# A change to a kernel

A Trainium2 kernel in Tile for eight cores. Each change is traced through the code before it is run; then its result is given, and at the end why.

## The inputs

From the reference program:

~~~python
D_MODEL = 2048
BATCH = 1
SEQ = 512
DEPTH = 1
N_MIXERS = 3
D_INNER = D_MODEL
DIFF_HEADS = 8
DIFF_QK_DIM = D_INNER // (2 * DIFF_HEADS)
DIFF_V_DIM = 2 * DIFF_QK_DIM
MOBA_HEADS = 16
MOBA_HEAD_DIM = D_INNER // MOBA_HEADS
MOBA_BLOCK = 256
MOBA_TOPK = 3
MOBA_Q_CHUNK = 32
FOX_HEADS = 16
FOX_HEAD_DIM = D_INNER // FOX_HEADS
FORGET_W_SCALE = 0.1
FORGET_B_MIN = 2.0
FORGET_B_MAX = 5.0
REL_BUCKETS = 32
REL_MAX_DIST = 128
REL_HEADS = 16
Q_BLOCK = 128
LN_EPS = 1e-5
RMS_EPS = 1e-5
NEG = -1e30
DN_ALPHA = (2.0 * DEPTH) ** 0.25
DN_BETA = (8.0 * DEPTH) ** -0.25
kernel_name = "hybrid_diff_moba_fox_deepnorm"
~~~

## The kernel

This version passes the check below.

~~~python
import math
import ml_dtypes
import numpy as np
import concourse.bass as bass
from concourse import mybir
from concourse.libnrt import PhysicalAddress, get_dma_mask_from_physical, logical_to_physical_core_id
from concourse.masks import make_identity
ACT = mybir.ActivationFunctionType
ALU = mybir.AluOpType
BF = mybir.dt.bfloat16
U16 = mybir.dt.uint16
F32 = mybir.dt.float32
PSUM = bass.MemoryType.PSUM
GROUPS = [list(range(8))]
ALPHA = 2.0 ** 0.25
LAM_INIT = 0.8 - 0.6 * math.exp(0.0)
EPS = 1e-5
NEG = -1e30
def input_shard_spec():
    a = ("core_a", "core_b", "hbm")
    spec = {"rel_bias": (None, a)}
    for i in (1, 2, 3):
        spec[f"w_in_{i}"] = (a, None)
        spec[f"w_out_{i}"] = (a, None)
    return spec
def _bucket_onehot():
    m = np.arange(640)
    n = 511 - m
    nf = np.maximum(n, 1).astype(np.float32)
    large = 16 + (np.log(nf / np.float32(16)) / np.float32(math.log(128 / 16)) * np.float32(16)).astype(np.int32)
    bucket = np.where(n < 16, np.maximum(n, 0), np.minimum(large, 31))
    hot = np.zeros((33, 640), np.float32)
    hot[bucket, m] = 1.0
    hot[:32, n < 0] = 0.0
    hot[32, n < 0] = NEG
    return hot.astype(ml_dtypes.bfloat16)
class Schedule:
    def __init__(self):
        self.ops = []
    def add(self, name, eng, dur, deps, fn, prio):
        self.ops.append([name, eng, dur, deps, fn, prio, None])
        return self.ops[-1]
    def emit(self):
        free, todo = {}, list(self.ops)
        placed = []
        while todo:
            best = None
            for o in todo:
                if any(d[6] is None for d, _ in o[3]):
                    continue
                ready = max([d[6] + lat for d, lat in o[3]], default=0.0)
                start = max(ready, free.get(o[1], 0.0))
                key = (round(start, 4), o[5])
                if best is None or key < best[0]:
                    best = (key, start, o)
            _, start, o = best
            o[6] = start + o[2]
            free[o[1]] = o[6]
            todo.remove(o)
            placed.append((start, len(placed), o))
        for _, _, o in sorted(placed, key=lambda p: p[:2]):
            if o[4] is not None:
                o[4]()
        return placed
def kernel(tc, ins, outs):
    nc = tc.nc
    x, w_in, w_out, out = ins["x"], ins["w_in_0"], ins["w_out_0"], outs[0]
    ET = mybir.EngineType
    with (
        tc.tile_pool(name="sb", bufs=1) as sb,
        tc.tile_pool(name="wk", bufs=2) as wk,
        tc.tile_pool(name="ps", bufs=1, space=PSUM) as ps,
        tc.tile_pool(name="dr", bufs=1, space=bass.MemoryType.DRAM) as dr,
        tc.manual_schedule(engines={ET.PE, ET.Activation, ET.DVE, ET.Pool, ET.SP}),
    ):
        every = [sb.tile([128, 8, 256], BF, name=f"every{i}") for i in range(4)]
        rows = [sb.tile([128, 8, 256], BF, name=f"rows{i}") for i in range(4)]
        stats = [sb.tile([128, 8, 6], F32, name=f"stats{i}") for i in range(4)]
        xTr = [sb.tile([128, 8, 256], BF, name=f"xTr{j}") for j in range(3)]
        shared = [t[:] for t in every + rows + stats + xTr]
        with tc.collective(replica_groups=GROUPS, shared_outs=shared, sems=16) as cc:
            def gather(dst, src, sem):
                inc = cc.remote_dma_broadcast_einops(
                    dst[:], src, remote_sem=cc.sems[sem], repeat="R p f -> S p R f", local_sem=cc.sems[15]
                )
                cc.wait_inc(cc.sems[sem], inc, acquire=[dst[:]])
                sent.append(src)
            def to_first(dst, src, sem, last):
                sent.append(src)
                for arm in tc.SwitchCoreId([ET.Pool], n=256):
                    rank = arm.logical % 8
                    chip = arm.logical - rank
                    cores = [logical_to_physical_core_id(chip + r, arm.node_id_4) for r in range(8)]
                    masks = [get_dma_mask_from_physical(c, cores[0]) for c in cores]
                    to = PhysicalAddress.from_phys(cores[0], node_id=arm.node_id_4)
                    assert cores[rank] == int(arm) % 128 and to.rid == arm.pa.rid
                    cc.remote_dma(
                        dst[:, rank, :], src, remote_sem=cc.sems[sem], pid=to.pnc, routing_id=to.rid,
                        dma_engine_mask=masks[rank], local_sem=cc.sems[15],
                    )
                    if last:
                        done = 11 * nc.gpsimd.remote_dma_broadcast_local_sem_inc + 4 * masks[rank].bit_count()
                        assert len(sent) == 15
                        cc.wait_inc(cc.sems[15], done, acquire_for_writing=sent, block_collective=True)
                    if rank == 0:
                        cc.wait_inc(cc.sems[sem], sum(m.bit_count() for m in masks), acquire=[dst[:]])
            def store(i, p0, p1, behind):
                for arm in tc.SwitchCoreId([ET.SP], n=256):
                    if arm.logical % 8 == 0:
                        dma = nc.sync.dma_start(
                            out=out[0, i * 128 + p0 : i * 128 + p1, :], in_=rows[i][p0:p1].rearrange("p a b -> p (a b)")
                        )
                        if behind is not None:
                            tc.add_manual_dep(
                                dma.ins, behind.ins.name,
                                mybir.DependencyInfo(mybir.DependencyClass.Sync, mybir.DependencyReason.DATA),
                                reason="keep this core's sends ahead of its stores",
                            )
            sent = []
            _body(tc, nc, ins, x, w_in, w_out, out, sb, wk, ps, dr, every, rows, stats, xTr, gather, to_first, store)
def _body(tc, nc, ins, x, w_in, w_out, out, sb, wk, ps, dr, every, rows, stats, xTr, gather, to_first, store):
    xv = x[0].rearrange("(b p) d -> p b d", p=128)
    NL = 4
    korder = [0, 1, 2, 3] + [NL + 3 * m + j for j in range(3) for m in range(4)]
    ident = sb.tile([128, 128], BF, name="ident")
    make_identity(nc, ident[:])
    warm = sb.tile([128, 512], BF, name="warm")
    nc.vector.memset(warm[:], 0.0)
    nhalf = sb.tile([128, 1], F32, name="nhalf")
    nc.vector.memset(nhalf[:], -0.5)
    epst = sb.tile([128, 1], F32, name="epst")
    nc.vector.memset(epst[:], EPS)
    ones = sb.tile([128, 128], F32, name="ones")
    nc.vector.memset(ones[:], 1.0)
    tabl = sb.tile([33, 2, 128], BF, name="tabl")
    nc.vector.memset(tabl[:], 1.0)
    xn = [sb.tile([128, 4, 256], BF, name=f"xn{c}") for c in range(NL // 2)]
    xo = sb.tile([128, 2, 384], BF, name="xo")
    wqk = [sb.tile([128, 2, 256], BF, name=f"wqk{kt}") for kt in range(16)]
    wv = [sb.tile([128, 2, 256], BF, name=f"wv{c}") for c in range(8)]
    wz = [sb.tile([128, 2, 256], BF, name=f"wz{c}") for c in range(8)]
    wo = sb.tile([128, 16, 256], BF, name="wo")
    lamv = sb.tile([128, 4], BF, name="lamv")
    subg = sb.tile([128, 2], BF, name="subg")
    xres = sb.tile([128, 4, 256], BF, name="xres")
    lng = sb.tile([128, 256], BF, name="lng")
    lnb = sb.tile([128, 256], BF, name="lnb")
    def load_wqk(kt):
        src = w_in[kt * 128 : (kt + 1) * 128, 0:4096].rearrange("p (c n) -> p c n", c=2)
        nc.sync.dma_start(out=wqk[kt][:], in_=src[:, :, bass.ds(col, 256)])
    def load_w2(dst, c, base):
        src = w_in[c * 256 : (c + 1) * 256, base : base + 2048].rearrange("(a p) n -> p a n", p=128)
        nc.sync.dma_start(out=dst[c][:], in_=src[:, :, bass.ds(col, 256)])
    def load_x(c, eng):
        eng.dma_start(out=xn[c][:], in_=xv[:, :, c * 256 : (c + 1) * 256])
    load_x(0, nc.scalar)
    pid = nc.sync.partition_id()
    col = nc.sync.snap(pid * 256)
    half = nc.sync.snap(pid % 2)
    rowx = nc.sync.snap(half * 256)
    colx = nc.sync.snap((pid // 2) * 384 + NL * 128)
    load_wqk(0)
    nc.sync.dma_start(
        out=xo[:], in_=x[0][bass.ds(rowx, 256), bass.ds(colx, 384)].rearrange("(b p) d -> p b d", p=128)
    )
    load_wqk(1)
    load_x(1, nc.sync)
    for kt in korder[2:]:
        load_wqk(kt)
    hot_d = nc.inline_tensor(_bucket_onehot(), name="bucket_onehot")
    hot = sb.tile([33, 640], BF, name="hot")
    nc.gpsimd.dma_start(out=hot[:], in_=hot_d[:])
    table = sb.tile([32, 2], BF, name="table")
    nc.gpsimd.dma_start(out=table[:], in_=ins["rel_bias"][:, :])
    for k, nm in enumerate(("lam_q1_0", "lam_k1_0", "lam_q2_0", "lam_k2_0")):
        nc.gpsimd.dma_start(out=lamv[:, k : k + 1], in_=ins[nm][:].rearrange("(p o) -> p o", o=1))
    nc.gpsimd.dma_start(out=subg[:], in_=ins["subln_g_0"][:].rearrange("(j p) -> p j", p=128))
    for c in range(8):
        load_w2(wv, c, 4096)
    for c in range(8):
        load_w2(wz, c, 6144)
    wov = w_out[:, :].rearrange("(k p) n -> p k n", p=128)
    for c in range(4):
        nc.sync.dma_start(out=wo[:, 4 * c : 4 * c + 4, :], in_=wov[:, 4 * c : 4 * c + 4, bass.ds(col, 256)])
    nc.sync.dma_start(out=xres[:], in_=xv[:, :, bass.ds(col, 256)])
    nc.sync.dma_start(out=lng[:], in_=ins["ln_g_0"][bass.ds(col, 256)].partition_broadcast(128))
    nc.sync.dma_start(out=lnb[:], in_=ins["ln_b_0"][bass.ds(col, 256)].partition_broadcast(128))
    xTl = sb.tile([128, NL, 512], BF, name="xTl")
    acc = [ps.tile([128, 512], F32, name=f"acc{m}", tag=f"acc{m}") for m in range(4)]
    def xT(kt):
        if kt < NL:
            return xTl[:, kt, :]
        m, j = divmod(kt - NL, 3)
        return xTr[j][:, 2 * m : 2 * m + 2, :].rearrange("p h s -> p (h s)")
    def xTb(kt, i):
        if kt < NL:
            return xTl[:, kt, i * 128 : (i + 1) * 128]
        m, j = divmod(kt - NL, 3)
        return xTr[j][:, 2 * m + i // 2, (i % 2) * 128 : (i % 2) * 128 + 128]
    def big():
        return ps.tile([128, 512], F32, name="big", tag="big", bufs=2)
    def small(shape, dt):
        return ps.tile(shape, dt, name="small", tag="small", bufs=2)
    def transpose_x(dst, blocks, eng):
        pt = ps.tile([128, 512], BF, name="pxt", tag=("big", "small")[eng], bufs=2)
        for b, src in enumerate(blocks):
            nc.tensor.transpose(pt[:, b * 128 : (b + 1) * 128], src, ident[:])
        n = 128 * len(blocks)
        (nc.vector.tensor_copy if eng == 0 else nc.scalar.copy)(out=dst, in_=pt[:, 0:n])
    def qk_proj(kt):
        for m in range(4):
            nc.tensor.matmul(
                acc[m][:], wqk[kt][:, m // 2, (m % 2) * 128 : (m % 2) * 128 + 128], xT(kt),
                start=(kt == 0), stop=(kt == korder[15]),
            )
    def local_x(kt):
        lo = (kt % 2) * 128
        transpose_x(xTl[:, kt, :], [xn[kt // 2][:, b, lo : lo + 128] for b in range(4)], kt % 2)
    pw = small([128, 512], F32)
    for _ in range(5):
        nc.tensor.matmul(pw[:], warm[:, 0:128], warm[:], start=True, stop=True)
    local_x(0)
    local_x(1)
    for j in range(3):
        xTo = sb.tile([128, 256], BF, name=f"xTo{j}")
        transpose_x(xTo[:], [xo[:, b, j * 128 : (j + 1) * 128] for b in range(2)], j % 2)
        gather(xTr[j], xTo[:], 12 + j)
        if j == 0:
            qk_proj(0)
    for kt in range(2, NL):
        local_x(kt)
        qk_proj(kt - 1)
    qk_proj(NL - 1)
    for kt in korder[NL : NL + 3]:
        qk_proj(kt)
    nc.vector.tensor_copy(out=tabl[0:32], in_=table[:].unsqueeze(2).to_broadcast([32, 2, 128]))
    bvec = sb.tile([128, 2, 640], BF, name="bvec")
    for h in range(2):
        pa = big()
        nc.tensor.matmul(pa[:], tabl[:, h, :], hot[:, 0:512], start=True, stop=True)
        pb = small([128, 128], F32)
        nc.tensor.matmul(pb[:], tabl[:, h, :], hot[:, 512:640], start=True, stop=True)
        nc.vector.tensor_copy(out=bvec[:, h, 0:512], in_=pa[:])
        nc.vector.tensor_copy(out=bvec[:, h, 512:640], in_=pb[:])
    scr = dr.tile([128 * 1280], BF, name="scr")
    nc.gpsimd.dma_start(out=scr[:].rearrange("(p k) -> p k", p=128), in_=bvec[:].rearrange("p h m -> p (h m)"))
    bias = sb.tile([128, 2, 512], BF, name="bias")
    skew = scr[127 : 127 + 128 * 1279].rearrange("(p k) -> p k", p=128)
    for h in range(2):
        nc.gpsimd.dma_start(out=bias[:, h, :], in_=skew[:, h * 640 : h * 640 + 512])
    for kt in korder[NL + 3 : 12]:
        qk_proj(kt)
    lamp = sb.tile([128, 2], F32, name="lamp")
    lamv2 = lamv[:].rearrange("p (a b) -> p a b", b=2)
    nc.vector.tensor_tensor(lamp[:].unsqueeze(2), lamv2[:, :, 0:1], lamv2[:, :, 1:2], ALU.mult)
    coef = sb.tile([128, 2], F32, name="coef")
    nc.vector.tensor_scalar(coef[:], subg[:], (1.0 - LAM_INIT) * 0.5 * 16.0, None, ALU.mult)
    plam = small([128, 2], F32)
    nc.tensor.matmul(plam[:], ones[:], lamp[:], start=True, stop=True)
    elam = sb.tile([128, 2], F32, name="elam")
    nc.scalar.activation(elam[:], plam[:], ACT.Exp)
    nlam = sb.tile([128, 1], F32, name="nlam")
    nc.vector.tensor_scalar(nlam[:], elam[:, 1:2], elam[:, 0:1], LAM_INIT, ALU.subtract, ALU.subtract)
    for kt in korder[12:]:
        qk_proj(kt)
    qT = sb.tile([128, 2, 512], BF, name="qT")
    kT = sb.tile([128, 2, 512], BF, name="kT")
    for h in range(2):
        nc.scalar.mul(out=qT[:, h, :], in_=acc[h][:], mul=128.0 ** -0.5)
        nc.vector.tensor_copy(out=kT[:, h, :], in_=acc[2 + h][:])
    sch = Schedule()
    pe, act, dve, pool, sp, dma = "PE", "ACT", "DVE", "POOL", "SP", "DMA"
    mm = 1.0 / 1950.0
    V = sb.tile([128, 4, 256], BF, name="V")
    psw = [ps.tile([128, 1024], BF, name=f"psw{b}", tag="small", bufs=2) for b in range(2)]
    pbig = [ps.tile([128, 512], F32, name=f"pbig{b}", tag="big", bufs=2) for b in range(2)]
    def t(shape, dt, name):
        return sb.tile(shape, dt, name=name)
    evac = sch.add("evac", act, 1.0, [], None, 0)
    sch_ops = {}
    def add(name, eng, dur, deps, fn, prio=5.0):
        sch_ops[name] = sch.add(name, eng, dur, [(sch_ops[d] if isinstance(d, str) else d, lat) for d, lat in deps], fn, prio)
    X = 0.15
    vseq = []
    order = "v0 v1 z0 v2 z1 v3 z2 z3".split()
    slot = {}
    for n, o in enumerate(order):
        slot[o] = n % 2
    def attention(i):
        W = (i + 1) * 128
        ssum = t([128, 2], F32, f"ssum{i}")
        L = [t([128, 512], F32, f"L{i}{h}") for h in range(2)]
        P = [t([128, 512], F32, f"P{i}{h}") for h in range(2)]
        mx = [t([128, 1], F32, f"mx{i}{h}") for h in range(2)]
        for h in (1, 0):
            S = acc[h]
            def f_s(h=h, S=S):
                nc.tensor.matmul(S[:, 0:W], qT[:, h, i * 128 : (i + 1) * 128], kT[:, h, 0:W], start=True, stop=True)
            def f_t(h=h, S=S):
                nc.vector.tensor_tensor_reduce(
                    L[h][:, 0:W], S[:, 0:W], bias[:, h, (3 - i) * 128 : 512], -1.0, 3e38, ALU.add, ALU.min, mx[h][:]
                )
            def f_e(h=h):
                nc.scalar.activation(
                    P[h][:, 0:W], L[h][:, 0:W], ACT.Exp, bias=mx[h][:], scale=-1.0, accum_out=ssum[:, h : h + 1]
                )
            prev = [(f"ttr{i-1}{h}", X)] if i else []
            add(f"S{i}{h}", pe, W * mm, [(evac, X)] + prev, f_s, 0.1 - 0.1 * h)
            add(f"ttr{i}{h}", dve, 0.07 + W * 1.04e-3, [(f"S{i}{h}", X + 0.05)], f_t, 2 + i - 0.1 * h)
            add(f"exp{i}{h}", act, 0.28 + W * 0.83e-3, [(f"ttr{i}{h}", X)], f_e, 2 + i - 0.1 * h)
        c = t([128, 1], F32, f"c{i}")
        r1 = t([128, 1], F32, f"r1{i}")
        e = t([128, 1], F32, f"e{i}")
        a = t([128, 512], BF, f"a{i}")
        aT = t([128, 512], BF, f"aT{i}")
        junk = t([128, 256], F32, f"junk{i}")
        ms = t([128, 1], F32, f"ms{i}")
        rstd = t([128, 1], F32, f"rstd{i}")
        on = t([128, 256], BF, f"on{i}")
        o = acc[2 + i % 2][:, 0:256]
        pa = psw[i % 2][:, 0:512]
        po = psw[i % 2][:, 512:768]
        pg = min(i + 1, 4)
        def f_c():
            nc.vector.scalar_tensor_tensor(c[:], ssum[:, 0:1], nlam[:], r1[:], ALU.mult, ALU.mult)
        def f_a():
            nc.vector.scalar_tensor_tensor(a[:, 0:W], P[1][:, 0:W], c[:], P[0][:, 0:W], ALU.mult, ALU.add)
        def f_e2():
            nc.vector.scalar_tensor_tensor(e[:], ssum[:, 0:1], 256.0 * EPS, ssum[:, 0:1], ALU.mult, ALU.mult)
        def f_trA():
            for b in range(i + 1):
                nc.tensor.transpose(pa[:, b * 128 : (b + 1) * 128], a[:, b * 128 : (b + 1) * 128], ident[:])
        def f_aT():
            nc.scalar.copy(out=aT[:, 0:W], in_=pa[:, 0:W])
        def f_att():
            for b in range(i + 1):
                nc.tensor.matmul(o, aT[:, b * 128 : (b + 1) * 128], V[:, b, :], start=(b == 0), stop=(b == i))
        def f_sq():
            nc.scalar.activation(junk[:], o, ACT.Square, accum_out=ms[:])
        def f_pow():
            nc.gpsimd.tensor_tensor(ms[:], ms[:], e[:], ALU.add)
            nc.gpsimd.tensor_tensor(rstd[:], ms[:], nhalf[:], ALU.pow)
        def f_norm():
            nc.vector.tensor_scalar(on[:], o, rstd[:], None, ALU.mult)
        def f_trO():
            for j in range(2):
                nc.tensor.transpose(po[:, j * 128 : (j + 1) * 128], on[:, j * 128 : (j + 1) * 128], ident[:])
        add(f"r{i}", dve, 0.08, [(f"exp{i}1", X)], lambda: nc.vector.reciprocal(r1[:], ssum[:, 1:2]), 1)
        add(f"c{i}", dve, 0.07, [(f"r{i}", X), (f"exp{i}0", X)], f_c, 1)
        add(f"a{i}", dve, 0.13 + W * 1.04e-3, [(f"c{i}", X)], f_a, 1)
        add(f"e{i}", dve, 0.07, [(f"a{i}", 0)], f_e2, 9)
        add(f"trA{i}", pe, W * mm, [(f"a{i}", X)] + ([(f"aT{i-2}", X)] if i > 1 else []), f_trA, 0)
        add(f"aT{i}", act, 0.06 + W * 0.83e-3, [(f"trA{i}", X + 0.05)], f_aT, 1)
        add(f"att{i}", pe, 2 * W * mm, [(f"aT{i}", X), (f"vev{i}", X)] + ([(f"norm{i-2}", X)] if i > 1 else []), f_att, 0)
        add(f"sq{i}", act, 0.36, [(f"att{i}", X + 0.05)], f_sq, 1)
        add(f"pow{i}", pool, 0.8, [(f"sq{i}", X), (f"e{i}", X)], f_pow, 1)
        add(f"norm{i}", dve, 0.39, [(f"pow{i}", X)], f_norm, 1)
        add(f"trO{i}", pe, 256 * mm, [(f"norm{i}", X)] + ([(f"og{i-2}", X)] if i > 1 else []), f_trO, 0)
        return po
    def project(name, last):
        kind, i = name[0], int(name[1])
        pb = pbig[slot[name]]
        free = [(last, X)] if last else []
        prev = free
        for n in range(32 if kind == "z" else 16):
            def f_v(kt=n):
                nc.tensor.matmul(
                    pb[:, 0:256], xTb(kt, i), wv[kt // 2][:, kt % 2, :], start=(kt == 0), stop=(kt == 15)
                )
            def f_z(j=n // 16, kt=n % 16):
                nc.tensor.matmul(
                    pb[:, j * 128 : (j + 1) * 128], wz[kt // 2][:, kt % 2, j * 128 : (j + 1) * 128], xTb(kt, i),
                    start=(kt == 0), stop=(kt == 15),
                )
            add(f"{name}_{n}", pe, (256 if kind == "v" else 128) * mm, prev + fill, f_v if kind == "v" else f_z, 3)
            prev = []
            fill[:] = [(f"{name}_{n}", 0)]
        end = fill[0][0]
        if kind == "v":
            add(f"vev{i}", act, 0.27, [(end, X + 0.05)], lambda: nc.scalar.copy(out=V[:, i, :], in_=pb[:, 0:256]), 0)
            return f"vev{i}"
        th = t([128, 256], F32, f"th{i}")
        zg = t([128, 256], F32, f"zg{i}")
        zgs[i] = zg
        add(f"th{i}", act, 0.27, [(end, X + 0.05)], lambda: nc.scalar.activation(th[:], pb[:, 0:256], ACT.Tanh, scale=0.5), 0)
        add(f"zg{i}", dve, 0.4, [(f"th{i}", X)],
            lambda: nc.vector.scalar_tensor_tensor(zg[:], th[:], 1.0, pb[:, 0:256], ALU.add, ALU.mult), 0)
        return f"zg{i}"
    def gate(i, po):
        gT = t([128, 256], BF, f"gT{i}")
        def f_og():
            for j in range(2):
                js = slice(j * 128, (j + 1) * 128)
                marks[f"og{i}"] = nc.vector.scalar_tensor_tensor(gT[:, js], po[:, js], coef[:, j : j + 1], zgs[i][:, js], ALU.mult, ALU.mult)
        add(f"og{i}", dve, 0.52, [(f"trO{i}", X + 0.05), (f"zg{i}", X)], f_og, 0)
        add(f"gs{i}", pool, 0.15, [(f"og{i}", X)], lambda: gather(every[i], gT[:], i), 0)
        add(f"ga{i}", dma, 1.456, [(f"gs{i}", 0.3)], None, 0)
    def out_proj(i):
        y = acc[i % 2][:, 0:256]
        z = t([128, 256], F32, f"zr{i}")
        st = t([128, 6], F32, f"st{i}")
        mv = t([128, 2], F32, f"mv{i}")
        rs = t([128, 1], F32, f"rs{i}")
        w = t([128, 256], F32, f"w{i}")
        fo = t([128, 256], BF, f"fo{i}")
        fos.append(fo)
        for k in range(16):
            def f_op(k=k):
                nc.tensor.matmul(
                    y, every[i][:, k // 2, (k % 2) * 128 : (k % 2) * 128 + 128], wo[:, k, :],
                    start=(k == 0), stop=(k == 15),
                )
            deps = [(f"ga{i}", 0.5)] + ([(f"zr{i-2}", X)] if i > 1 else []) if k == 0 else [(f"op{i}_{k-1}", 0)]
            add(f"op{i}_{k}", pe, 256 * mm, deps, f_op, OP_PRIO[i] - k * 0.01)
        def f_zr():
            nc.vector.scalar_tensor_tensor(z[:], xres[:, i, :], ALPHA, y, ALU.mult, ALU.add)
            marks[f"zr{i}"] = nc.vector.bn_stats(st[:], z[:])
        add(f"zr{i}", dve, 0.8, [(f"op{i}_15", X + 0.05)], f_zr, 0)
        add(f"ss{i}", pool, 0.15, [(f"zr{i}", X)], lambda: gather(stats[i], st[:], 4 + i), 0)
        add(f"sa{i}", dma, 0.068, [(f"ss{i}", 0.3)], None, 0)
        def f_rs():
            nc.gpsimd.tensor_scalar(rs[:], mv[:, 1:2], EPS, None, ALU.add)
            nc.gpsimd.tensor_tensor(rs[:], rs[:], nhalf[:], ALU.pow)
        add(f"mv{i}", dve, 0.12, [(f"sa{i}", 0.5)], lambda: nc.vector.bn_aggr(mv[:], stats[i][:].rearrange("p a b -> p (a b)")), 0)
        if i == 0:
            add(f"rs{i}", pool, 0.78, [(f"mv{i}", X)], f_rs, 0)
        else:
            add(f"sd{i}", act, 0.2, [(f"mv{i}", X), ("tab", 0)],
                lambda: nc.scalar.activation(rs[:], mv[:, 1:2], ACT.Sqrt, bias=epst[:]), 0)
            add(f"rs{i}", dve, 0.08, [(f"sd{i}", X)], lambda: nc.vector.reciprocal(rs[:], rs[:]), 0)
        add(f"w{i}", dve, 0.4, [(f"mv{i}", X)],
            lambda: nc.vector.scalar_tensor_tensor(w[:], z[:], mv[:, 0:1], lng[:], ALU.subtract, ALU.mult), 0)
        def f_fo():
            marks[f"fo{i}"] = nc.vector.scalar_tensor_tensor(fo[:], w[:], rs[:], lnb[:], ALU.mult, ALU.add)
        add(f"fo{i}", dve, 0.4, [(f"rs{i}", X), (f"w{i}", X)], f_fo, 0)
        add(f"rw{i}", pool, 0.6, [(f"fo{i}", X)], lambda: to_first(rows[i], fo[:], 8 + i, i == 3), 0)
        add(f"ra{i}", dma, 0.3, [(f"rw{i}", 0.2)], None, 0)
    fill, zgs, fos, marks = [], [None] * 4, [], {}
    OP_PRIO = [2.5, 4, 4, 4]
    last = {}
    for n, o in enumerate(order):
        if n >= 2:
            prev = last[order[n - 2]]
        else:
            prev = None
        last[o] = project(o, prev)
    for i in range(4):
        po = attention(i)
        gate(i, po)
    tab = t([128, 1], F32, "tab")
    add("tab", act, 1.5, [("th3", 0), ("sq3", 0)], lambda: nc.scalar.activation(tab[:], epst[:], ACT.Sqrt), 0)
    for i in range(4):
        out_proj(i)
    stores = [(0, 0, 64, None), (0, 64, 128, "og2"), (1, 0, 128, "zr3"), (2, 0, 128, "fo3"), (3, 0, 128, None)]
    for n, (i, p0, p1, hold) in enumerate(stores):
        add(f"os{n}", sp, 0.38, [(f"ra{i}", 1.0)] + ([(hold, X)] if hold else []),
            lambda a=(i, p0, p1), hold=hold: store(*a, marks.get(hold)), n * 0.1)
        add(f"oa{n}", dma, 0.0114 * (p1 - p0), [(f"os{n}", 0.65)], None, 0)
    sch.emit()
~~~

## The check

Each version is built for the chip and then run in the instruction-level simulator with its race detector on. The run must end, and the outputs must be finite and agree with the reference within bounds. A version can fail by a data race, a semaphore race, a deadlock, NaN or inf, wrong values, a read of memory that it has not written, or a refusal by the build. The simulator fills memory that was never written with NaN and refuses most reads of bytes that still belong to an earlier tile. Tile gives a tile its slot at its first write; tiles of one tag take their slots in the order in which the code first writes them, while other ready work may be reordered; a deadlock over slots is found when the kernel is built.

## Change 1, to the kernel above

~~~diff
--- before.py
+++ after.py
@@ -94,16 +94,17 @@
                     masks = [get_dma_mask_from_physical(c, cores[0]) for c in cores]
                     to = PhysicalAddress.from_phys(cores[0], node_id=arm.node_id_4)
                     assert cores[rank] == int(arm) % 128 and to.rid == arm.pa.rid
-                    cc.remote_dma(
-                        dst[:, rank, :], src, remote_sem=cc.sems[sem], pid=to.pnc, routing_id=to.rid,
-                        dma_engine_mask=masks[rank], local_sem=cc.sems[15],
-                    )
+                    if rank > 0:
+                        cc.remote_dma(
+                            dst[:, rank, :], src, remote_sem=cc.sems[sem], pid=to.pnc, routing_id=to.rid,
+                            dma_engine_mask=masks[rank], local_sem=cc.sems[15],
+                        )
                     if last:
-                        done = 11 * nc.gpsimd.remote_dma_broadcast_local_sem_inc + 4 * masks[rank].bit_count()
-                        assert len(sent) == 15
+                        mine = 4 * masks[rank].bit_count() if rank > 0 else 0
+                        done = 11 * nc.gpsimd.remote_dma_broadcast_local_sem_inc + mine
                         cc.wait_inc(cc.sems[15], done, acquire_for_writing=sent, block_collective=True)
                     if rank == 0:
-                        cc.wait_inc(cc.sems[sem], sum(m.bit_count() for m in masks), acquire=[dst[:]])
+                        cc.wait_inc(cc.sems[sem], sum(m.bit_count() for m in masks[1:]), acquire=[dst[:]])
             def store(i, p0, p1, behind):
                 for arm in tc.SwitchCoreId([ET.SP], n=256):
                     if arm.logical % 8 == 0:
@@ -132,7 +133,7 @@
     nc.vector.memset(epst[:], EPS)
     ones = sb.tile([128, 128], F32, name="ones")
     nc.vector.memset(ones[:], 1.0)
-    tabl = sb.tile([33, 2, 128], BF, name="tabl")
+    tabl = sb.tile([33, 2], BF, name="tabl")
     nc.vector.memset(tabl[:], 1.0)
     xn = [sb.tile([128, 4, 256], BF, name=f"xn{c}") for c in range(NL // 2)]
     xo = sb.tile([128, 2, 384], BF, name="xo")
@@ -154,24 +155,23 @@
     def load_x(c, eng):
         eng.dma_start(out=xn[c][:], in_=xv[:, :, c * 256 : (c + 1) * 256])
     load_x(0, nc.scalar)
+    hot_d = nc.inline_tensor(_bucket_onehot(), name="bucket_onehot")
+    hot = sb.tile([33, 640], BF, name="hot")
+    nc.scalar.dma_start(out=hot[:], in_=hot_d[:])
+    nc.scalar.dma_start(out=tabl[0:32], in_=ins["rel_bias"][:, :])
     pid = nc.sync.partition_id()
     col = nc.sync.snap(pid * 256)
     half = nc.sync.snap(pid % 2)
     rowx = nc.sync.snap(half * 256)
     colx = nc.sync.snap((pid // 2) * 384 + NL * 128)
-    load_wqk(0)
     nc.sync.dma_start(
         out=xo[:], in_=x[0][bass.ds(rowx, 256), bass.ds(colx, 384)].rearrange("(b p) d -> p b d", p=128)
     )
+    load_wqk(0)
     load_wqk(1)
     load_x(1, nc.sync)
     for kt in korder[2:]:
         load_wqk(kt)
-    hot_d = nc.inline_tensor(_bucket_onehot(), name="bucket_onehot")
-    hot = sb.tile([33, 640], BF, name="hot")
-    nc.gpsimd.dma_start(out=hot[:], in_=hot_d[:])
-    table = sb.tile([32, 2], BF, name="table")
-    nc.gpsimd.dma_start(out=table[:], in_=ins["rel_bias"][:, :])
     for k, nm in enumerate(("lam_q1_0", "lam_k1_0", "lam_q2_0", "lam_k2_0")):
         nc.gpsimd.dma_start(out=lamv[:, k : k + 1], in_=ins[nm][:].rearrange("(p o) -> p o", o=1))
     nc.gpsimd.dma_start(out=subg[:], in_=ins["subln_g_0"][:].rearrange("(j p) -> p j", p=128))
@@ -221,6 +221,19 @@
         nc.tensor.matmul(pw[:], warm[:, 0:128], warm[:], start=True, stop=True)
     local_x(0)
     local_x(1)
+    pa, pb = big(), big()
+    nc.tensor.matmul(pa[0:2, :], tabl[:], hot[:, 0:512], start=True, stop=True)
+    nc.tensor.matmul(pb[0:2, 0:128], tabl[:], hot[:, 512:640], start=True, stop=True)
+    bvec = sb.tile([2, 640], BF, name="bvec")
+    nc.vector.tensor_copy(out=bvec[:, 0:512], in_=pa[0:2, :])
+    nc.vector.tensor_copy(out=bvec[:, 512:640], in_=pb[0:2, 0:128])
+    scr = dr.tile([2, 640], BF, name="scr")
+    nc.gpsimd.dma_start(out=scr[:], in_=bvec[:])
+    bias = sb.tile([128, 2, 512], BF, name="bias")
+    for h in range(2):
+        row = scr[h : h + 1, :]
+        skew = bass.AP(row.tensor, row.offset + 127, [[-1, 128], [1, 512]])
+        nc.gpsimd.dma_start(out=bias[:, h, :], in_=skew)
     for j in range(3):
         xTo = sb.tile([128, 256], BF, name=f"xTo{j}")
         transpose_x(xTo[:], [xo[:, b, j * 128 : (j + 1) * 128] for b in range(2)], j % 2)
@@ -233,21 +246,6 @@
     qk_proj(NL - 1)
     for kt in korder[NL : NL + 3]:
         qk_proj(kt)
-    nc.vector.tensor_copy(out=tabl[0:32], in_=table[:].unsqueeze(2).to_broadcast([32, 2, 128]))
-    bvec = sb.tile([128, 2, 640], BF, name="bvec")
-    for h in range(2):
-        pa = big()
-        nc.tensor.matmul(pa[:], tabl[:, h, :], hot[:, 0:512], start=True, stop=True)
-        pb = small([128, 128], F32)
-        nc.tensor.matmul(pb[:], tabl[:, h, :], hot[:, 512:640], start=True, stop=True)
-        nc.vector.tensor_copy(out=bvec[:, h, 0:512], in_=pa[:])
-        nc.vector.tensor_copy(out=bvec[:, h, 512:640], in_=pb[:])
-    scr = dr.tile([128 * 1280], BF, name="scr")
-    nc.gpsimd.dma_start(out=scr[:].rearrange("(p k) -> p k", p=128), in_=bvec[:].rearrange("p h m -> p (h m)"))
-    bias = sb.tile([128, 2, 512], BF, name="bias")
-    skew = scr[127 : 127 + 128 * 1279].rearrange("(p k) -> p k", p=128)
-    for h in range(2):
-        nc.gpsimd.dma_start(out=bias[:, h, :], in_=skew[:, h * 640 : h * 640 + 512])
     for kt in korder[NL + 3 : 12]:
         qk_proj(kt)
     lamp = sb.tile([128, 2], F32, name="lamp")
@@ -402,8 +400,7 @@
         mv = t([128, 2], F32, f"mv{i}")
         rs = t([128, 1], F32, f"rs{i}")
         w = t([128, 256], F32, f"w{i}")
-        fo = t([128, 256], BF, f"fo{i}")
-        fos.append(fo)
+        fo = rows[i][:, 0, :]
         for k in range(16):
             def f_op(k=k):
                 nc.tensor.matmul(
@@ -431,11 +428,11 @@
         add(f"w{i}", dve, 0.4, [(f"mv{i}", X)],
             lambda: nc.vector.scalar_tensor_tensor(w[:], z[:], mv[:, 0:1], lng[:], ALU.subtract, ALU.mult), 0)
         def f_fo():
-            marks[f"fo{i}"] = nc.vector.scalar_tensor_tensor(fo[:], w[:], rs[:], lnb[:], ALU.mult, ALU.add)
+            marks[f"fo{i}"] = nc.vector.scalar_tensor_tensor(fo, w[:], rs[:], lnb[:], ALU.mult, ALU.add)
         add(f"fo{i}", dve, 0.4, [(f"rs{i}", X), (f"w{i}", X)], f_fo, 0)
-        add(f"rw{i}", pool, 0.6, [(f"fo{i}", X)], lambda: to_first(rows[i], fo[:], 8 + i, i == 3), 0)
+        add(f"rw{i}", pool, 0.6, [(f"fo{i}", X)], lambda: to_first(rows[i], fo, 8 + i, i == 3), 0)
         add(f"ra{i}", dma, 0.3, [(f"rw{i}", 0.2)], None, 0)
-    fill, zgs, fos, marks = [], [None] * 4, [], {}
+    fill, zgs, marks = [], [None] * 4, {}
     OP_PRIO = [2.5, 4, 4, 4]
     last = {}
     for n, o in enumerate(order):
~~~

### Trace

1. The diff, hunk by hunk.
   - `to_first`: rank 0 sends nothing. The `sems[15]` total and the `sems[8+i]` total change, and the assert on `sent` goes.
   - `tabl` shrinks from [33, 2, 128] to [33, 2].
   - `hot` and the bias table load through `nc.scalar`, the table straight into `tabl[0:32]`. `table` is gone, and the `xo` load moves ahead of `load_wqk(0)`.
   - The bias block moves to before the `xTo` loop. `pa` and `pb` both come from tag "big", `bvec` and `scr` are [2, 640], and `skew` becomes a hand-built pattern with step -1.
   - `fo` becomes `rows[i][:, 0, :]`, and the list `fos` goes.

2. Counts in `to_first`. Each core makes three gathers of `xTr`, four of `every` and four of `stats`, which is 11 broadcasts on `sems[15]`. Ranks 1 to 7 add four `remote_dma` calls each, so `11 * inc + 4 * masks[rank].bit_count()` is what arrives there. Rank 0 issues none and has `mine = 0`, so its total is exactly the 11 broadcasts. On `sems[8+i]` rank 0 receives from ranks 1..7, and `sum(... for m in masks[1:])` counts those seven. Waiting for the full totals is what the Trainium skill's DMA page demands: only the full count means the data has landed. The counts agree for i=0, i=1, i=2 and i=3.

3. Bytes of `rows[i]` on core 0. Remote cores write `dst[:, rank, :]` with rank 1..7. DVE writes slot 0 in `f_fo` through `fo = rows[i][:, 0, :]`. Slot r covers elements 256r to 256r+255 of each partition, so the writes are disjoint. Could a core r > 0 have its slot 0 overwritten from outside? Every send targets `cores[0]`, so no remote write reaches core r's `rows`. Its slot 0 is a private source, as the old `fo` tile was.

4. Does rank 0's store see slot 0? Previously the self-send carried it; now the writer is `f_fo` on DVE. `rw{i}` is added with dep `fo{i}`, so `f_fo` is traced first. `cc.wait_inc(..., acquire=[dst[:]])` then takes over all of `rows[i]`, slot 0 included, and `store` reads after `ra{i}`. Tile tracks the write and the read on the same tile, so the `store` DMA has either a direct edge to DVE or one through the Pool acquire. How the acquire records a local write into a shared tile is not printed. On the printed lines the store is ordered.

5. Does `acquire_for_writing=sent` make a cycle on rank 0? At i=3 it names `rows[0..3][:, 0, :]`, which stores 0 to 2 may still be reading. Those stores depend on earlier acquires, and stores 1 and 2 also on `og2` and `zr3`; store 3 depends on `fo3`. None depends on rw3, so if Pool waits for them it ends. A store traced after rw3 waits for Pool instead, and Pool waits only on 11 own sends and seven arrivals. There is no loop.

6. Cross-core order on Pool: rank 0 waits at rw0 for the others' rows. They need the same earlier gathers, which every core traces in the same order before rw0. Nothing rank 0 still owes holds them.

7. `tabl`. `nc.vector.memset(tabl[:], 1.0)` fills 33 rows, then the ACT DMA writes rows 0..31; Tile orders the two writes. Row 32 stays 1.0, the multiplier of `hot[32, n<0] = NEG`. Is the DMA legal on ACT? By the Trainium skill's DMA page, a casting DMA needs GpSimd. `x` and `w_in_0` already load into BF tiles through scalar and sync, so those inputs are bf16. The dtype of `rel_bias` is not printed; a bf16 input like the others makes this a plain copy. `hot` is bf16 from `astype(ml_dtypes.bfloat16)`.

8. The matmuls. lhsT is [33, 2] and rhs is [33, 512], giving [2, 512] in `pa[0:2, :]`, exactly 2 KiB per partition. The second gives [2, 128] in `pb[0:2, 0:128]`. Both have `start=True` and lie in separate banks. The copies read exactly those two partitions, so no unwritten PSUM is read.

9. Slots of tag "big" (two). `local_x(0)` takes one, `pa` the other, and `pb` reuses the first after DVE copied `xTl[:, 0, :]`. `xTo0` then takes `pa`'s slot after its copy into `bvec`, and `xTo2` takes `pb`'s. PE order is transposes, `pa`, `pb`, then `xTo0`; DVE order is the `xTl` copy, two `bvec` copies, then `xTo0`. The first writes follow the same order, so no slot deadlock arises. "small" loses two users and keeps the alternation. The total stays four `acc`, two "big", two "small": eight banks.

10. The skew. The old address was 127 + 1279p + 640h + k, which is row p at column 640h + 127 - p + k, and every row held the same vector. The new one is 640h + 127 - p + k in a [2, 640] tile. At h=0, p=0 it reads 127..638; at p=64, 63..574; at p=127, 0..511. At h=1, p=0 it ends at 1278, below 1280. Values match and stay in bounds.

11. Is the hand-built AP ordered behind the `scr` write? It uses `row.tensor` and `row.offset` of the tile, so it names the same tensor. Even an extent computed naively from a negative step, 127..511 for h=0, overlaps the full write, so the semaphore wait is kept. The skill's warning on hand-built patterns concerns the SBUF side, while this one is on DRAM. The Trainium skill does not say whether a DMA source may step backwards; each row is a contiguous 1024-byte run at an element-aligned address.

12. Pool neighbours: the `scr` write and two `bias` loads now sit ahead of the first gather. They need `bvec`, which needs only local DMAs and compute, so every core reaches its gather. The `xo` reorder keeps `rowx` and `colx` defined before use. `fos` has no remaining reader, and `f_fo` passes `fo` as an AP, as does `to_first`. SBUF use shrinks.

13. Weighing. No fault was found. The riskiest new access is the local DVE write into the shared `rows[i][:, 0, :]`, closed by rw's dep on `fo{i}` and `acquire=[dst[:]]` before the store. Next come the step -1 source and the dtype of `rel_bias`, where a refusal would be the likely form. The forecast is that the version passes.

Verdict before the run: it passes the check (chance of passing: 80 in 100).

### Result

The version was refused by the build.

~~~text
ValueError: I-266: neuron-cc cannot compile the DMA traced at kernel.py:282. Its source access pattern on scr_263 is [[-1, 128], [1, 512]] ([step, count] in elements, after Bass reshaped it to match the other side), starting at element 127. Dim 0 has a step of -1, and only a later dim may step backwards through DRAM. Issue one DMA for each step of dim 0, or copy in forward order and reorder afterwards (a matmul with a flipped identity reverses the partitions of finite values).
~~~

## Trying a fix

The message names the source of a bias load: `[[-1, 128], [1, 512]]` on `scr_263`, starting at element 127. These are the step, count and start of `skew = bass.AP(row.tensor, row.offset + 127, [[-1, 128], [1, 512]])` at h=0. The start at h=1 would be 767, with the same refused step. The change shrank `scr` to one row per head, so partition p could start at 127 - p only by stepping dim 0 backwards. A repair can supply that shift with a forward dim 0. With 128 copies at pitch 1280, a step of 1279 reaches column 127 - p of row p. Repeating the two-row `bvec` in the store to `scr` keeps the small matmuls and copies, and each load's row stays a contiguous run. Flipping the vector instead would need single-element runs; one DMA per partition and head would need 256 loads.

~~~diff
--- before.py
+++ after.py
@@ -228,11 +228,12 @@
     nc.vector.tensor_copy(out=bvec[:, 0:512], in_=pa[0:2, :])
     nc.vector.tensor_copy(out=bvec[:, 512:640], in_=pb[0:2, 0:128])
-    scr = dr.tile([2, 640], BF, name="scr")
-    nc.gpsimd.dma_start(out=scr[:], in_=bvec[:])
+    scr = dr.tile([128 * 1280], BF, name="scr")
+    nc.gpsimd.dma_start(
+        out=scr[:].rearrange("(p h m) -> h p m", h=2, m=640), in_=bvec[:].unsqueeze(1).to_broadcast([2, 128, 640])
+    )
     bias = sb.tile([128, 2, 512], BF, name="bias")
+    skew = scr[127 : 127 + 128 * 1279].rearrange("(p k) -> p k", p=128)
     for h in range(2):
-        row = scr[h : h + 1, :]
-        skew = bass.AP(row.tensor, row.offset + 127, [[-1, 128], [1, 512]])
-        nc.gpsimd.dma_start(out=bias[:, h, :], in_=skew)
+        nc.gpsimd.dma_start(out=bias[:, h, :], in_=skew[:, h * 640 : h * 640 + 512])
     for j in range(3):
         xTo = sb.tile([128, 256], BF, name=f"xTo{j}")
~~~

Both bias loads now step forward by 1279 and address 127 + 1279p + 640h + k, inside the 163840 elements written. The store names each destination element once and repeats only its source, in 256 runs of 640 elements. The new risk is the zero step in the middle dim of an SBUF source. The local write into `rows[i]`, never reached by the refused build, could hide a second fault. Both seem less likely than a pass. Chance of passing: 77 in 100.

The patched version passed the check.

The run confirms that the build takes the forward skew and the zero-step source, and that the values agree; it was not run on a chip. The patch cures the fault and keeps the small matmuls, giving up the one-row-per-head `scr`. "never reached by the refused build" is not shown: the message tells where the DMA was traced, not where the build stopped. No other printed pattern needs mending.

## Why change 1 failed

By the message's rule, only a later dim of a DRAM access pattern may step backwards, and dim 0 here carries the partitions. Addresses play no part: at h=0 the pattern covers elements 0 to 638 of 1280, all in bounds. In the starting kernel each partition had its own copy, so 127 + 1279p, which equals 1280p + 127 - p, gave the same backward skew with a forward step.

On a chip. The build refuses this version, so no program exists and nothing reaches a chip.

The trace in hindsight. Step 11 went wrong. It reached the deciding place, asked whether a DMA source may step backwards, then closed on "each row is a contiguous 1024-byte run at an element-aligned address". Alignment and contiguous rows say nothing about the sign of dim 0. Step 13 even named the "step -1 source" and a refusal as the form a fault there would take, yet ranked it below the write to `rows[i][:, 0, :]`.

The code held a clue: the removed lines spent 128 copies on getting the skew with a forward step, and step 10 showed that both address formulas read the same values without asking why.

Steps 5 and 6 were also false about Pool. `cc.wait_inc` executes nothing by default, so rank 0's Pool does not wait at rw0 for other rows; only the `block_collective=True` wait holds it, on the send count. The seven arrivals of step 5 therefore do not hold Pool, and a store that only reads `rows[0]`, `rows[1]` or `rows[2]` is not held by `acquire_for_writing`, which binds later writes. For step 4, the store as a later reader of `acquire=[dst[:]]` does wait for the remote count itself, but no acquire runs on Pool for it to follow. The other named worries, the dtype of `rel_bias` and the local write into `rows[i]`, did not stop the patched version.

To carry over. When a change replaces replicated DRAM rows by a hand-built skew, check the sign of each step as well as the addresses: by this message, dim 0 of a DRAM pattern may not step backwards, though a later dim may.
